# A change to a kernel

A Trainium2 kernel in raw Bass for eight cores. Each change is traced through the code before it is run; then its result is given, and at the end why.

## The inputs

From the reference program:

~~~python
D_MODEL = 1024
BATCH = 16
SEQ = 2048
DEPTH = 1
DEC_BATCH = 32
DEC_SEQ = 1
PAST_LEN = 16384
PAGE_SIZE = 128
POOL_WINDOWS = (2, 4, 8, 16)
POOL_GROUP = D_MODEL // 8
POOL_WIDTH = POOL_GROUP * len(POOL_WINDOWS)
POOL_STATE = max(POOL_WINDOWS) - 1
HEAD_DIM = 64
HEADS_PER_GROUP = 4
ATTN_GROUPS = ((128, 1), (512, 4), (2048, 16))
N_ATTN_GROUPS = len(ATTN_GROUPS)
GROUP_WIDTH = HEADS_PER_GROUP * HEAD_DIM
QKV_WIDTH = N_ATTN_GROUPS * 3 * GROUP_WIDTH
IN_WIDTH = POOL_WIDTH + QKV_WIDTH + 2 * D_MODEL
FFN_DIM = ((8 * D_MODEL // 3 + 127) // 128) * 128
ROPE_THETA = 10000.0
RMS_EPS = 1e-6
Q_BLOCK = 128
NEG_INF = -1e30
kernel_name = "hybrid_pool_dilated_attn_macaron_step"
def setup_inputs(seed: int = 0) -> dict:
    key = jax.random.key(seed)
    ks = iter(jax.random.split(key, 32))
    f32 = jnp.float32
    def nrm(shape, scale):
        return scale * jax.random.normal(next(ks), shape, f32)
    def gain(shape):
        return 1.0 + 0.02 * jax.random.normal(next(ks), shape, f32)
    kv_shape = lambda w: (DEPTH, DEC_BATCH, min(w, PAST_LEN), 2, HEADS_PER_GROUP, HEAD_DIM)
    return {
        'x_prompt': nrm((BATCH, SEQ, D_MODEL), 1.0),
        'x_sample': nrm((DEC_BATCH, DEC_SEQ, D_MODEL), 1.0),
        'state_pool': nrm((DEPTH, DEC_BATCH, POOL_STATE, POOL_WIDTH), 1.0),
        'cache_kv_w128': nrm(kv_shape(ATTN_GROUPS[0][0]), 1.0),
        'cache_kv_w512': nrm(kv_shape(ATTN_GROUPS[1][0]), 1.0),
        'cache_kv_w2048': nrm(kv_shape(ATTN_GROUPS[2][0]), 1.0),
        'norm_ffn1': gain((DEPTH, D_MODEL)),
        'ffn1_w_gate': nrm((DEPTH, D_MODEL, FFN_DIM), D_MODEL ** -0.5),
        'ffn1_w_up': nrm((DEPTH, D_MODEL, FFN_DIM), D_MODEL ** -0.5),
        'ffn1_w_down': nrm((DEPTH, FFN_DIM, D_MODEL), FFN_DIM ** -0.5),
        'norm_mix': gain((DEPTH, D_MODEL)),
        'w_in': nrm((DEPTH, D_MODEL, IN_WIDTH), D_MODEL ** -0.5),
        'w_pool_grp': nrm((DEPTH, len(POOL_WINDOWS), POOL_GROUP, POOL_GROUP), POOL_GROUP ** -0.5),
        'pool_scale': gain((DEPTH, POOL_WIDTH)),
        'w_pool_br': nrm((DEPTH, POOL_WIDTH, D_MODEL), POOL_WIDTH ** -0.5),
        'w_attn_br': nrm((DEPTH, GROUP_WIDTH, D_MODEL), GROUP_WIDTH ** -0.5),
        'w_o': nrm((DEPTH, D_MODEL, D_MODEL), D_MODEL ** -0.5),
        'norm_ffn2': gain((DEPTH, D_MODEL)),
        'ffn2_w_gate': nrm((DEPTH, D_MODEL, FFN_DIM), D_MODEL ** -0.5),
        'ffn2_w_up': nrm((DEPTH, D_MODEL, FFN_DIM), D_MODEL ** -0.5),
        'ffn2_w_down': nrm((DEPTH, FFN_DIM, D_MODEL), FFN_DIM ** -0.5),
        'norm_final': gain((D_MODEL,)),
    }
~~~

## The kernel

This version passes the check below. Parts that the changes do not touch are left out, as marked.

~~~python
import collections
import contextlib
import math
import numpy as np
import concourse.bass as bass
import concourse.mybir as mybir
from concourse.bass_utils import run_bass_kernel_spmd
F32 = mybir.dt.float32
BF16 = mybir.dt.bfloat16
AF = mybir.ActivationFunctionType
ALU = mybir.AluOpType
D = 1024
FF = 2816
NJ = FF // 128
T = 512
SEQ = 2048
NSEQ = 2
NTILE = SEQ // T
NPAIR = NSEQ * NTILE // 2
NS = 4
PAST = 16384
EPS = 1e-6
GROUPS = ((128, 1), (512, 4), (2048, 16))
PWIN = (2, 4, 8, 16)
NR = 16
# ... lines 26 to 36 left out
A, B, S = 0, 1, 2
class Points:
    def __init__(self, nc, es, known=None):
        self.nc, self.es, self.known = nc, es, known
        self.sems, self.count, self.noted, self.banks = {}, collections.Counter(), {}, {}
# ... lines 42 to 45 left out
    def inc(self, kind, *key, on=None, by=1):
        name = on or kind
        self.count[name] += by
        self.noted[(kind,) + key] = (name, self.count[name])
        return self.sem(name), by
    def same(self, kind, *key, to):
        self.noted[(kind,) + key] = self.noted[to]
    def at(self, kind, *key):
        if self.known is None:
            return self.sem("unknown"), 1
        name, value = self.known["points"][(kind,) + key]
        return self.sem(name), value
    def bank_of(self, *point):
        return 0 if self.known is None else self.known["banks"][point]
# ... lines 60 to 62 left out
    def wait_ge(self, sem, value):
        if self.passed.get(id(sem), 0) < value:
            self.eng.wait_ge(sem, value)
            self.passed[id(sem)] = value
class BankRing:
    def __init__(self, pts):
        self.pts, self.free, self.after = pts, collections.deque(range(8)), [None] * 8
# ... lines 70 to 72 left out
        before, self.after[b] = self.after[b], freed
        self.pts.banks[point] = b
        return b, before
    def take(self, point):
        b = self.free.popleft()
        self.pts.banks[point] = b
        return b, self.after[b]
    def give(self, b, freed):
        self.after[b] = freed
        self.free.append(b)
# ... lines 83 to 101 left out
    for _ in range(NPAIR):
        ffn(FF1)
        for _ in range(2):
            uses.extend((PRJ + i, 8) for i in PROJ_CHUNKS)
        for _ in range(2):
# ... lines 107 to 142 left out
def proj_steps(i):
    out = [(("u", i, g), 1.72) for g in range(4)] + ([(("pool_mm", A), 0.0)] if i == B else [])
    for g in range(3):
        out += [(("qkA", i, g, 0), 1.72), (("qkB", i, g, 0), 1.72)]
        out += [(("v", i, g, 0), 1.75), (("v", i, g, 1), 1.75)]
        out += [(("qkA", i, g, 1), 1.72), (("qkB", i, g, 1), 1.72)]
    return out
# ... lines 150 to 162 left out
    for c, g, which in units_of(t):
# ... lines 164 to 175 left out
def sample_steps():
    out = [(("s_mid",), 0.5)] + [(("s_self", h), 0.8) for h in range(4)] + [(("s_selfpv",), 2.4)]
    for b in range(NS):
        out += [(("s_sc", b), 2.4), (("s_pv", b), 2.4)]
    return out + [(("s_out",), 0.0)]
def main_steps():
    out = []
    for m in range(8):
        out += [(("gp", 0, m), 1.72), (("ga", 0, m), 3.0)]
    out.append((("pool_mm", 1), 0.0))
# ... lines 186 to 194 stand in the diff
    for m in range(8):
        out += [("gp", 1, m)] + ([("normA",)] if m == 0 else []) + [("ga", 1, m)] + ([("gs", m)] if p == 0 else [])
    for m in range(8):
# ... lines 198 to 204 stand in the diff
    pe, act, dve, pool, sp = Waiter(nc.tensor), Waiter(nc.scalar), Waiter(nc.vector), Waiter(nc.gpsimd), Waiter(nc.sync)
    din = lambda name, shape: nc.dram_tensor(name, list(shape), F32, kind="ExternalInput").ap()
    dout = lambda name, shape: nc.dram_tensor(name, list(shape), F32, kind="ExternalOutput").ap()
    x_d = din("x", [NSEQ, NTILE, 128, 8, T])
# ... lines 209 to 211 left out
    cache_d = [din("c%d" % w, [NS, w, 2, 256]) for (w, _) in GROUPS]
# ... lines 213 to 234 left out
    mem = Mem(nc, es)
# ... lines 236 to 241 left out
    ones = mem("ones", [128, 128], BF16)
# ... lines 243 to 250 left out
    ucarry = mem("ucarry", [128, 4, 15], F32)
    kT0 = mem("kT0", [128, 3, 2, T], BF16)
# ... lines 253 to 261 stand in the diff
    rstds = mem("rstds", [128, NS], F32)
    rope_s = mem("rope_s", [128, 2, NS], F32)
# ... lines 264 to 276 left out
    pself = [mem("pself%d" % h, [NS, 3, NS], BF16) for h in range(4)]
    attnTs = mem("attnTs", [128, 2, NS], BF16)
# ... lines 279 to 287 stand in the diff
    ffn = mem.layout(0, [("actTA", [128, NJ, T], BF16), ("actTB", [128, NJ, T], BF16), ("stmp0", [128, T], F32), ("stmp1", [128, T], F32)])
    ystg = [mem.layout(i * AB + 6 * T * 2, [("ystg", [128, 8, T], F32)])["ystg"] for i in range(2)]
    mix = mem.layout(0, [("uext%d" % g, [128, (NR + w - 1) * NI], F32) for g, w in enumerate(PWIN)]
                     + [("wtmp%d" % i, [128, (NR + 15) * NI], F32) for i in range(2)]
                     + [("pT", [128, 4, T], BF16), ("fx", [128, 64], F32), ("qT0", [128, 6, T], BF16), ("qT1", [128, 6, T], BF16),
                        ("poolT", [128, 4, T], BF16)]
                     + [("pbuf%d" % i, [128, T], BF16) for i in range(4)]
                     + [("attnT%d" % i, [128, 2, T], BF16) for i in range(2)] + [("rden", [128, T], F32), ("vnewb", [NS, 768], BF16)])
# ... lines 296 to 298 left out
    pbuf = [mix["pbuf%d" % i] for i in range(4)]
    qT, attnT = [mix["qT0"], mix["qT1"]], [mix["attnT0"], mix["attnT1"]]
    pT, fx, poolT, rden, vnewb = mix["pT"], mix["fx"], mix["poolT"], mix["rden"], mix["vnewb"]
    actT, stmp = [ffn["actTA"], ffn["actTB"], actTs], [ffn["stmp0"], ffn["stmp1"]]
    ps = [es.enter_context(nc.psum_tensor("ps%d" % i, [128, 512], F32)) for i in range(8)]
# ... lines 304 to 311 left out
    def tile_of(p, i):
        return p // 2, 2 * (p % 2) + i
# ... lines 314 to 320 left out
        p, which, sg = nk
# ... lines 322 to 350 left out
    def pe_program():
        mm = nc.tensor.matmul
        banks = BankRing(pts)
        norm_bank, waiting = {}, []
        def spin(n):
# ... lines 356 to 358 left out
            pe.wait_ge(*at("ones"))
# ... lines 360 to 368 left out
        def mean(nk, c):
# ... lines 370 to 372 left out
            mm(ps[norm_bank[nk]][:, 0:n], meanm[:], sq_buf(nk, c)[:, 0:n], start=c == 0, stop=c == 7).then_inc(*inc("mean", nk, c))
# ... lines 374 to 377 left out
        def dense8(point, freed, w, cc, h, n, normed):
# ... lines 379 to 381 left out
            for kc in range(8):
                pe.wait_ge(*at("scale", normed, kc))
# ... lines 384 to 404 left out
        def down(p, f, hooks):
# ... lines 406 to 411 left out
            for mp in range(4):
                for gi in range(2):
                    for m in (2 * mp, 2 * mp + 1):
                        for sg in group(p, gi):
# ... lines 416 to 430 left out
                            waiting.append(((p, n3, sg), m))
                for k in range(3):
                    same("wfree", L0 + 3 * mp + k, to=("down", p, f, group(p, 1)[-1], 2 * mp + 1))
        held, accum = {}, {}
# ... lines 435 to 444 left out
        def qkA(p, i, g, isk):
# ... lines 446 to 451 left out
            for kc in range(8):
                pe.wait_ge(*at("scale", (p, 1, i), kc))
# ... lines 454 to 465 left out
        def v(p, i, g, half):
            L = use_proj(p, i) + 3 + 3 * g
            pe.wait_ge(*at("w", L))
            b, before = banks.next(("v", p, i, g, half), ("vcopy", p, i, g, half))
            if before:
                pe.wait_ge(*at(*before))
            for bb in range(2):
                q = 2 * half + bb
                for kc in range(8):
                    pe.wait_ge(*at("scale", (p, 1, i), kc))
                    rows = hseg[i][:, kc, q:T:4] if g == 0 else hseg[i][:, kc, q * 128:(q + 1) * 128]
                    ins = mm(ps[b][:, bb * 256:(bb + 1) * 256], rows, wbuf(L)[:, kc, :], start=kc == 0, stop=kc == 7)
            ins.then_inc(*inc("v", p, i, g, half))
            last = ("v", p, i, g, half)
            if half and p == 0 and i == B:
                last = ("vs", g)
                b, before = banks.next(last, ("vscopy", g))
                if before:
                    pe.wait_ge(*at(*before))
                for kc in range(8):
                    pe.wait_ge(*at("scale", (p, 1, S), kc))
                    ins = mm(ps[b][0:NS, 0:256], hTs[:, kc, :], wbuf(L)[:, kc, :], start=kc == 0, stop=kc == 7)
                ins.then_inc(*inc("vs", g))
            if half:
                same("wfree", L, to=last)
# ... lines 491 to 500 left out
            return {"tile_position": (96, 0)} if h == 3 else {}
        def col(g, k):
            return slice(k, T, 4) if g == 0 else slice(k * 128, (k + 1) * 128)
        def sc(p, i, c, g, which):
            t = tile_of(p, i)[1]
            blocks = blocks_of(t, g, which)
# ... lines 507 to 514 left out
            for n, (uu, tt, ku) in enumerate(blocks):
                for ab in range(2):
                    for e in range(2):
                        h = 2 * c + e
                        rows = slice(32 * h, 32 * h + 32)
                        ins = mm(ps[bk[e]][:, uu * 128:(uu + 1) * 128], kTg[g][rows, tt % 3, ab, col(g, ku)], qT[i][rows, 2 * g + ab, col(g, uu)],
                                 start=ab == 0, stop=ab == 1, **tp(h))
                        if n == len(blocks) - 1 and ab == 1:
                            ins.then_inc(*inc("sc", p, i, c, g, which, e))
        def pv(p, i, c, g, which):
            t = tile_of(p, i)[1]
# ... lines 526 to 553 stand in the diff
            kr = 32 * (t + 1)
            if part == 0:
                held["sc2"] = []
                for e in range(2):
                    b, before = banks.take(("sc", p, i, c, 2, "all", e))
                    if before:
                        pe.wait_ge(*at(*before))
                    held["sc2"].append(b)
                pe.wait_ge(*at("q", p, i, 2))
                pe.wait_ge(*at("k", p, i, 2))
            for r in range(8 * part, 8 * part + 8):
                for ab in range(2):
                    for e in range(2):
                        h = 2 * c + e
                        rows = slice(32 * h, 32 * h + 32)
                        ins = mm(ps[held["sc2"][e]][0:kr, r * 32:(r + 1) * 32], kT2[rows, ab, r * 128:r * 128 + kr], qT[i][rows, 4 + ab, r * 32:(r + 1) * 32],
                                 start=ab == 0, stop=ab == 1, **tp(h))
                        if r == 15 and ab == 1:
                            ins.then_inc(*inc("sc", p, i, c, 2, "all", e))
            if part:
# ... lines 574 to 600 stand in the diff
            dense8(("gp", p, i, m), ("tanh0", p, i, m), wbuf(L), m % 2, hseg[i], T, (p, 1, i))
        def branches(p, i, m, n, pt, at_):
            L = use_gates(p, i) + 3 * (m // 2) + 2
            cs = slice(m % 2 * 128, (m % 2 + 1) * 128)
            pe.wait_ge(*at("w", L))
            b, before = banks.next(("bp", p, i, m), ("merge0", p, i, m))
            if before:
                pe.wait_ge(*at(*before))
            for kc in range(4):
                ins = mm(ps[b][:, 0:n], wbuf(L)[:, kc, cs], pt[:, kc, 0:n], start=kc == 0, stop=kc == 3)
            ins.then_inc(*inc("bp", p, i, m))
            b, before = banks.next(("ba", p, i, m), ("merge1", p, i, m))
            if before:
                pe.wait_ge(*at(*before))
            for kc in range(2):
                ins = mm(ps[b][:, 0:n], wbuf(L)[:, 4 + kc, cs], at_[:, kc, 0:n], start=kc == 0, stop=kc == 1)
            ins.then_inc(*inc("ba", p, i, m))
        def ga(p, i, m):
            L = use_gates(p, i) + 3 * (m // 2)
            pe.wait_ge(*at("w", L + 1))
            dense8(("ga", p, i, m), ("tanh1", p, i, m), wbuf(L + 1), m % 2, hseg[i], T, (p, 1, i))
# ... lines 622 to 628 stand in the diff
                    same("wfree", L + k, to=("ba", p, i, m))
        def gs(m):
# ... lines 631 to 648 left out
        def wo(p, i, m):
            L = use_gates(p, B if i == S else i) + 12 + m // 2
            n, src = (NS, mergedTs) if i == S else (T, mT)
# ... lines 652 to 665 left out
            waiting.append(((p, 2, i), m))
            if m % 2 and (i == A or p > 0 or i == S):
                same("wfree", L, to=("wo", p, i, m))
        def s_mid():
            for g in range(4):
# ... lines 671 to 674 left out
                mm(ps[b][:, 0:NS], wgrp[:, g, :], pTs[:, g, :], start=True, stop=True).then_inc(*inc("pms", g))
        NUM, DEN, SELF = 32, 36, 16
        hb = []
        def s_self(h):
            if h == 0:
# ... lines 680 to 686 left out
                for k in range(4):
                    mm(ps[hb[k]][:, :], zeros[0:1, 0:128], mask01[0:1, :, :, :].rearrange("p a b k -> p (a b k)"), start=True, stop=False,
                       skip_group_check=True)
            rows = slice(32 * h, 32 * h + 32)
# ... lines 691 to 697 left out
        def s_selfpv():
            pe.wait_ge(*at("vnewb"))
            for h in range(4):
                half = (h % 2) * 64
# ... lines 702 to 706 left out
        def s_sc(bb):
            pe.wait_ge(*at("kcs", bb))
            for h in range(4):
                rows = slice(32 * h, 32 * h + 32)
# ... lines 711 to 715 left out
        def s_pv(bb):
            pe.wait_ge(*at("vcs", bb))
            for h in range(4):
                half = (h % 2) * 64
# ... lines 720 to 725 left out
        def s_out():
            for h in range(4):
                banks.give(hb[h], ("attnsh", h))
        def normB(p):
# ... lines 730 to 831 left out
    def pbuf_of(p, i, c, g, which):
        k = units_of(tile_of(p, i)[1]).index((c, g, which))
        return (2 * (pbuf_base[(p, i)] + k)) % 4, (2 * (pbuf_base[(p, i)] + k) + 1) % 4
# ... lines 835 to 839 left out
    two_before = {x: all_units[k - 2] for k, x in enumerate(all_units) if k >= 2}
    def act_program():
# ... lines 842 to 860 left out
        def norm_head(nk):
# ... lines 862 to 864 left out
            if sg != S:
                if rstd_was[sg]:
                    act.wait_ge(*at("scale", rstd_was[sg], 7))
                rstd_was[sg] = nk
            f(out=r[:, 0:n], in_=ps[bank_of("norm", *nk)][:, 0:n], func=AF.Ln, bias=EPS, scale=1.0).then_inc(*inc("ln", *nk))
            act.wait_ge(*at("ln", *nk))
            f(out=r[:, 0:n], in_=r[:, 0:n], func=AF.Exp, scale=-0.5).then_inc(*inc("rstd", nk))
        stmp_was, stmp_n = {}, [0, 0]
        def silu(p, fi, sg, j):
# ... lines 874 to 886 left out
            f(out=out[:, 0:n], in_=ps[bank_of("gate", p, fi, sg, j)][:, 0:n], func=AF.Silu).then_inc(*inc("silu", p, fi, sg, j))
# ... lines 888 to 904 left out
        def u(p, i, g):
# ... lines 906 to 910 left out
            nc.scalar.copy(out=f_out, in_=ps[bank_of("u", p, i, g)][:, :].rearrange("p (r j c) -> p r j c", j=4, r=4)).then_inc(*inc("ucopy", p, i, g))
            if p == 0 and i == B:
                act.wait_ge(*at("us", g))
                nc.scalar.copy(out=unew[:, g, :], in_=ps[bank_of("us", g)][:, 0:NS]).then_inc(*inc("uscopy", g))
        def qkB(p, i, g, isk):
# ... lines 916 to 923 left out
            else:
                nc.scalar.copy(out=kTg[g][:, t % 3, :, :], in_=kf[:, :, :]).then_inc(*inc("k", p, i, g))
            nc.scalar.dma_start(out=kp_d[g][s, t if g == 2 else 0], in_=kf[:, :, :]).then_inc(*inc("kout", p, i, g, by=16))
        def v(p, i, g, half):
            s, t = tile_of(p, i)
            last = t == NTILE - 1
            vtok = mixx[(2 * p + 2) % 3]["vtok"]
            q0 = 2 * half
# ... lines 932 to 949 stand in the diff
                ins.then_inc(*inc("vcopy", p, i, g, half))
                if last and half:
                    act.wait_ge(*at("vcopy", p, i, g, half))
                    nc.scalar.dma_start(out=vp_d[1][s, 0], in_=vtok[:, :, :]).then_inc(*inc("vout", p, i, g, by=16, on="vout1"))
            else:
                if last:
# ... lines 956 to 970 stand in the diff
            nc.scalar.dma_start(out=vp_d[2][s, t], in_=mixx[(2 * p + 2) % 3]["vtok"][:, :, :]).then_inc(*inc("vout", p, i, 2, by=16, on="vout2"))
        def pool_mm(p, i):
            act.wait_ge(*at("pscale_half"))
            for g in range(4):
                act.wait_ge(*at("pm", p, i, g))
                nc.scalar.mul(poolT[:, g, :], ps[bank_of("pm", p, i, g)][:, :], pscale[:, g:g + 1]).then_inc(*inc("pscale", p, i, g))
        def exps(p, i, c, g, which):
            t = tile_of(p, i)[1]
            rows = 32 * (t + 1) if g == 2 else 128
# ... lines 980 to 983 left out
            was = two_before.get((p, i, c, g, which))
            for e in range(2):
                pb = pbuf[pbuf_of(p, i, c, g, which)[e]]
                act.wait_ge(*at("sc", p, i, c, g, which, e))
                if was:
# ... lines 989 to 1003 stand in the diff
            point = ("ga" if k else "gp", p, i, m)
# ... lines 1005 to 1012 left out
            f(out=gt[:, k, 0:n], in_=ps[bank_of(*point)][:, 0:n], func=AF.Tanh, scale=0.5).then_inc(*inc("tanh%d" % k, p, i, m))
        def s_mid():
            for g in range(4):
                act.wait_ge(*at("pms", g))
                nc.scalar.mul(poolTs[:, g, :], ps[bank_of("pms", g)][:, 0:NS], pscale[:, g:g + 1]).then_inc(*inc("pscales", g))
            act.wait_ge(*at("kfs"))
            nc.scalar.copy(out=kTs[:, :, :], in_=kfs[:, :, :]).then_inc(*inc("kTs"))
            act.wait_ge(*at("vscopy", 2))
            nc.scalar.copy(out=vnewb[:, :], in_=vnew[:, :]).then_inc(*inc("vnewb"))
# ... lines 1022 to 1030 left out
        def mixing(p):
            for step in mix_order(p):
# ... lines 1033 to 1035 left out
                elif what == "normB":
                    for sg in group(p, 1):
                        norm_head((p, 1, sg))
                    preload(AF.Exp)
                elif what == "qkB":
                    qkB(p, *a)
                    if a[1:] == (2, 1):
# ... lines 1043 to 1056 stand in the diff
                    tanh(p, *a, 1)
                elif what == "gs":
# ... lines 1059 to 1073 left out
        nc.scalar.copy(out=dummy[:, 3:4], in_=dummy[:, 2:3])
# ... lines 1075 to 1120 left out
    def dve_program():
        tt, stt = nc.vector.tensor_tensor, nc.vector.scalar_tensor_tensor
        def square(nk, c):
            p, which, sg = nk
            dve.wait_ge(*at("x", p, sg, c))
            was = sq_dve_was.get((c // 2) % 2)
            if was:
                dve.wait_ge(*at("mean", *was))
            sq_dve_was[(c // 2) % 2] = (nk, c)
            x = xseg(p, sg)
            tt(out=sq_buf(nk, c)[:, :], in0=x[:, c, :], in1=x[:, c, :], op=ALU.mult).then_inc(*inc("sq", nk, c, on="sq_dve"))
        sq_dve_was = {}
        def scale(nk, cs=range(8)):
# ... lines 1134 to 1146 left out
            for c in cs:
# ... lines 1148 to 1153 left out
                stt(out=out[:, c, 0:n], in0=x[:, c, 0:n], scalar=gains[:, which, c:c + 1], in1=rseg[sg][:, 0:n], op0=ALU.mult, op1=ALU.mult
                    ).then_inc(*inc("scale", nk, c))
        stmp_n = [0, 0]
        def mul(p, fi, sg, j):
            n = width[sg]
            if sg == S:
                src = stmps[j % 2]
            else:
                src = stmp[stmp_n[sg] % 2]
# ... lines 1163 to 1167 left out
            tt(out=actT[sg][:, j, 0:n], in0=src[:, 0:n], in1=ps[bank_of("up", p, fi, sg, j)][:, 0:n], op=ALU.mult).then_inc(*inc("mul", p, fi, sg, j))
# ... lines 1169 to 1188 left out
        def rotate(a, b, sg, t, outA, outB, keys, on=None):
            n = width[sg]
            cos, sin = ropeseg[sg][:, 0, 0:n], ropeseg[sg][:, 1, 0:n]
            pa, pb, ra, rb, out = keys
# ... lines 1193 to 1197 left out
            tt(out=t[:, 2, 0:n], in0=a, in1=sin, op=ALU.mult).then_inc(*inc(*ra))
            dve.wait_ge(*at(*pb))
            tt(out=t[:, 1, 0:n], in0=b, in1=sin, op=ALU.mult)
            tt(out=t[:, 3, 0:n], in0=b, in1=cos, op=ALU.mult).then_inc(*inc(*rb))
            dve.wait_ge(*at(*rb))
            tt(out=outA, in0=t[:, 0, 0:n], in1=t[:, 1, 0:n], op=ALU.subtract)
            tt(out=outB, in0=t[:, 2, 0:n], in1=t[:, 3, 0:n], op=ALU.add).then_inc(*inc(*out, on=on))
        kf_was, rotate_was = [None], [None, None]
        def qkB(p, i, g, isk):
# ... lines 1207 to 1221 left out
            if p == 0 and i == B:
                dve.wait_ge(*at("consts_s"))
                keys = (("qas", g, isk), ("qbs", g, isk), ("rope_as", g, isk), ("rope_bs", g, isk))
                out = kfs if isk else qTs
                rotate(ps[bank_of(*keys[0])][:, 0:NS], ps[bank_of(*keys[1])][:, 0:NS], S, rtmps, out[:, 2 * g, :], out[:, 2 * g + 1, :],
# ... lines 1227 to 1241 stand in the diff
            if g < 2:
                bl = blocks_of(t, g, which)
# ... lines 1244 to 1258 stand in the diff
            for k, point in ((0, ("bp", p, i, m)), (1, ("ba", p, i, m))):
                dve.wait_ge(*at("tanh%d" % k, p, i, m))
                dve.wait_ge(*at(*point))
                stt(out=gt[:, k, 0:n], in0=gt[:, k, 0:n], scalar=1.0, in1=ps[bank_of(*point)][:, 0:n], op0=ALU.add, op1=ALU.mult
# ... lines 1263 to 1267 left out
            tt(out=out[:, m, 0:n], in0=gt[:, 0, 0:n], in1=gt[:, 1, 0:n], op=ALU.add).then_inc(*inc("merge", p, i, m))
        def xadd(p, i, m):
            n, x = width[i], xseg(p, i)
            dve.wait_ge(*at("wo", p, i, m))
            tt(out=x[:, m, 0:n], in0=ps[bank_of("wo", p, i, m)][:, 0:n], in1=x[:, m, 0:n], op=ALU.add).then_inc(*inc("xadd", p, i, m))
        def s_mid():
# ... lines 1274 to 1279 left out
            tt(out=wsum[:, :, :], in0=wsum[:, :, :], in1=unew[:, :, :], op=ALU.add).then_inc(*inc("wsum"))
            dve.wait_ge(*at("wsum"))
            for g, w in enumerate(PWIN):
                stt(out=pTs[:, g, :], in0=wsum[:, g, :], scalar=1.0 / w, in1=unew[:, g, :], op0=ALU.mult, op1=ALU.subtract).then_inc(*inc("pTs", g))
# ... lines 1284 to 1288 left out
        def s_out():
            for h in range(4):
                hs = slice((h % 2) * 64, (h % 2) * 64 + 64)
                b = bank_of("hb", h)
                dve.wait_ge(*at("s_pv", NS - 1, h))
                nc.vector.reciprocal(out=rdens[hs, :], in_=ps[b][hs, 36:36 + NS]).then_inc(*inc("rdens", h))
                dve.wait_ge(*at("rdens", h))
                stt(out=attnTs[hs, h // 2, :], in0=ps[b][hs, 32:32 + NS], scalar=0.5, in1=rdens[hs, :], op0=ALU.mult, op1=ALU.mult
                    ).then_inc(*inc("attnsh", h))
            same("attns", to=("attnsh", 3))
        def mixing(p):
            for step in mix_order(p):
                what, a = step[0], step[1:]
                if what == "normB":
                    for sg in group(p, 1):
# ... lines 1304 to 1317 stand in the diff
                    gated(0, S, a[0])
                elif what == "wo":
# ... lines 1320 to 1322 left out
                elif what == "normA":
                    scale((p, 2, A))
# ... lines 1325 to 1331 left out
        nc.vector.memset(ones[:], 1.0).then_inc(*inc("ones"))
# ... lines 1333 to 1337 left out
        for p in range(NPAIR):
# ... lines 1339 to 1359 left out
            if p == 0:
                dve.wait_ge(*at("consts"))
                nc.vector.tensor_scalar(pscale[:], pscale[:], 0.5, 0.0, op0=ALU.mult, op1=ALU.add).then_inc(*inc("pscale_half"))
# ... lines 1363 to 1376 left out
    def pool_program():
        tt = nc.gpsimd.tensor_tensor
# ... lines 1379 to 1391 left out
        def pooling(p, i, g):
# ... lines 1393 to 1414 left out
            for step in range(g + 1):
# ... lines 1416 to 1418 left out
                tt(out=dst[:, lo:L], in0=cur[:, lo:L], in1=cur[:, lo - d:L - d], op=ALU.add).then_inc(*inc("wsums", p, i, g, step))
# ... lines 1420 to 1422 left out
            u0 = uext[g][:, c0:L]
            row = lambda ap: ap.rearrange("p (r c) -> p r c", c=NI)[:, :, 0]
            if t == 0:
                pool.wait_ge(*at("consts"))
                tt(out=fx[:, 0:16], in0=row(cur[:, c0:L]), in1=rcnt[:, g, :], op=ALU.mult).then_inc(*inc("fx", p, i, g))
                pool.wait_ge(*at("fx", p, i, g))
            nc.gpsimd.tensor_scalar(cur[:, c0:L], cur[:, c0:L], 1.0 / w, 0.0, op0=ALU.mult, op1=ALU.add).then_inc(*inc("wmean", p, i, g))
# ... lines 1430 to 1443 left out
        def copies():
            for g in (2, 1, 0):
                rows = GROUPS[g][0]
                for bb in range(NS):
                    src = cache_d[g][bb, 1:rows, :, :].rearrange("r t f -> (r t f)")
# ... lines 1449 to 1454 left out
                    for k in range(npc):
                        yield dst[k * pc:(k + 1) * pc].rearrange("(a c) -> a c", a=16), src[k * pc:(k + 1) * pc].rearrange("(a c) -> a c", a=16)
# ... lines 1457 to 1463 left out
        def sample_kc(bb):
# ... lines 1465 to 1470 stand in the diff
            nc.gpsimd.dma_start(out=vcb, in_=vcs_d[:, bb]).then_inc(*inc("vcs", bb, by=16))
        def y_out(p, sg):
            s, t = tile_of(p, sg)
            pool.wait_ge(*at("scale", (p, 3, sg), 7))
            nc.gpsimd.dma_start(out=y_d[s, t], in_=ystg[sg][:, :, :]).then_inc(*inc("y", p, sg, by=16, on="y%d" % sg))
        def mixing(p):
            done = {}
            for step in mix_order(p):
# ... lines 1479 to 1498 left out
                elif what == "s_selfpv":
                    sample_kc(0)
                    sample_vc(0)
# ... lines 1502 to 1507 stand in the diff
        pool.wait_ge(*at("x", 0, A, 4))
        load_to(4)
        nc.gpsimd.dma_start(out=mask01[:], in_=mask01_d[:, :, :, :]).then_inc(*inc("mask01a", by=16, on="consts_b"))
        nc.gpsimd.dma_start(out=mask2[:], in_=mask2_d[:, :]).then_inc(*inc("mask2a", by=16, on="consts_b"))
# ... lines 1512 to 1517 stand in the diff
                    if p > 1:
# ... lines 1519 to 1542 left out
    def sp_program():
# ... lines 1544 to 1560 left out
        def x_whole(p, sg, after=None):
# ... lines 1562 to 1571 left out
        def mixing(p):
            for step in mix_order(p):
# ... lines 1574 to 1585 left out
                elif what == "ropeB":
                    sp.wait_ge(*at("rope_b", p, A, 2, 1))
                    dma(out=rope[:], in_=rope_d[tile_of(p, B)[1]].rearrange("a p n -> p a n")).then_inc(*inc("rope", p, B, by=16))
                elif what == "s_mid":
# ... lines 1590 to 1594 left out
                    dma(out=vn_d[:, :], in_=vnew[:, :]).then_inc(*inc("vn", by=16))
# ... lines 1596 to 1608 left out
        for p in range(NPAIR):
            for gi, jp in gateup_order(p, 0):
                if p == 1 and gi == 0 and jp == 0:
                    sp.wait_ge(*at("scale", (0, 3, B), 7))
# ... lines 1613 to 1649 left out
def build():
    _, known = write_program(None)
# ... lines 1652 to 1654 left out
    for which in (0, 1):
# ... lines 1656 to 1667 left out
def _tok():
    col = np.arange(T)
    return NR * _run(col % NI) + 4 * ((col // NI) % 4) + col // 128
def _consts():
# ... lines 1672 to 1679 left out
    half = 32
# ... lines 1681 to 1695 left out
    def put(w, c0, r0=0, at=0, more=False):
# ... lines 1697 to 1750 left out
def assemble(results):
# ... lines 1752 to 1758 left out
    for g, (w, _) in enumerate(GROUPS):
# ... lines 1760 to 1768 left out
        kvp.append(np.stack([k_, v_], axis=2).reshape(16, min(w, SEQ), 2, 4, 64)[None])
# ... lines 1770 to 1774 left out
    for g, (w, _) in enumerate(GROUPS):
        new = np.stack([kn[:, g], vn[:, g]], axis=1)[:, None]
# ... lines 1777 to 1783 left out
~~~

## The check

Each version is built for the chip and then run in the instruction-level simulator with its race detector on. The run must end, and the outputs must be finite and agree with the reference within bounds. A version can fail by a data race, a semaphore race, a deadlock, NaN or inf, wrong values, a read of memory that it has not written, or a refusal by the build. The simulator fills memory that was never written with NaN and refuses most reads of bytes that still belong to an earlier tile.

## Change 1, to the kernel above

~~~diff
--- before.py
+++ after.py
@@ -186,9 +186,10 @@
     return out + [(("wo", 0, m), 1.72) for m in range(8)]
 def mix_order(p):
     tA = 2 * (p % 2)
-    out = [s for s, _ in proj_steps(A)[:2]] + [("normB",)] + [s for s, _ in proj_steps(A)[2:]] + [("ropeB",)]
+    out = [s for s, _ in proj_steps(A)[:2]] + [("normB",)] + [s for s, _ in proj_steps(A)[2:]] + [("ropeB",), ("v2", A)]
     attn_A, attn_B = attn_steps(A, tA), attn_steps(B, tA + 1)
     out += list(merge(proj_steps(B), 38.0, attn_A, 21.5 if tA else 19.0))
+    out.append(("v2", B))
     if p == 0:
         attn_B = attn_B + sample_steps()
     out += list(merge(main_steps(), 52.0, attn_B, 21.5 + (24.0 if p == 0 else 0.0)))
@@ -198,7 +199,7 @@
         out += [("wo", 1, m)] + ([("wos", m)] if p == 0 else [])
     return out
 def write_program(known):
-    nc = bass.Bass("TRN2", target_bir_lowering=False)
+    nc = bass.Bass("TRN2", target_bir_lowering=False, dynamic_dma_scratch_size=4096)
     es = contextlib.ExitStack()
     pts = Points(nc, es, known)
     inc, at, same, bank_of = pts.inc, pts.at, pts.same, pts.bank_of
@@ -253,9 +254,16 @@
     kT1 = mem("kT1", [128, 3, 2, T], BF16)
     kT2 = mem("kT2", [128, 2, NTILE * T], BF16)
     kTg = (kT0, kT1, kT2)
-    V0 = mem("V0", [128, 9, 256], BF16)
-    V1 = mem("V1", [128, 3, 4, 256], BF16)
-    V2 = mem("V2", [128, 16, 256], BF16)
+    V0 = mem("V0", [128, 9, 384], BF16)
+    V1 = mem("V1", [128, 12, 384], BF16)
+    V2 = mem("V2", [128, 16, 384], BF16)
+    V = (V0, V1, V2)
+    def v_heads(blocks):
+        return blocks.rearrange("p b (c x d) -> p b c x d", c=2, x=3)[:, :, :, 0:3:2, :]
+    def v_ones(blocks):
+        return blocks.rearrange("p b (c x d) -> p b c x d", c=2, x=3)[:, :, :, 1, :]
+    def heads(blocks):
+        return blocks.rearrange("p b (c x d) -> p b c x d", c=2, x=2)
     ring = [mem("w%d" % i, [128, 8, 256], BF16) for i in range(NRING)]
     xs = mem("xTs", [128, 8, NS], F32)
     hTs = mem("hTs", [128, 8, NS], BF16)
@@ -279,9 +287,9 @@
     rdens = mem("rdens", [128, NS], F32)
     mergedTs = mem("mergedTs", [128, 8, NS], BF16)
     gts = mem("gts", [128, 2, NS], F32)
-    vnew = V2[64:64 + NS, 0:6, :].rearrange("p a c -> p (a c)").bitcast(F32)
+    vnew = mem("vnew", [NS, 768], F32)
     kcb = [k[:, 2, :, :].rearrange("p a n -> p (a n)")[:, 0:768].rearrange("p (g a k) -> p g a k", g=3, a=2) for k in (kT0, kT1)]
-    vcb = V1[:, 2, :, :].rearrange("p a n -> p (a n)")[:, 0:768].rearrange("p (g c) -> p g c", g=3)
+    vcb = V1[:, 8:10, :].rearrange("p a n -> p (a n)").rearrange("p (g c) -> p g c", g=3)
     XB, AB = 8 * T * 4, NJ * T * 2
     mixx = [mem.layout(i * XB, [("rtmp", [128, 4, T], F32), ("kf", [128, 2, T], F32), ("vtok", [128, 4, 256], F32)]) for i in range(3)]
     xb = [mem("xT%d" % i, [128, 8, T], F32) for i in range(3)]
@@ -526,28 +534,19 @@
             blocks = blocks_of(t, g, which)
             new = g == 0 and which == "cur"
             if new:
-                for what in ("num", "den"):
-                    b, before = banks.take((what, p, i, c))
+                for e in range(2):
+                    accum[e], before = banks.take(("acc", p, i, c, e))
                     if before:
                         pe.wait_ge(*at(*before))
-                    accum[what] = b
-            num, den = accum["num"], accum["den"]
             pb = [pbuf[x] for x in pbuf_of(p, i, c, g, which)]
+            pe.wait_ge(*at("vones_again" if p else "vones"))
             for half in range(2):
                 pe.wait_ge(*at("vcopy", p, i, g, half))
             for e in range(2):
                 pe.wait_ge(*at("mask", p, i, c, g, which, e))
-            for n, (uu, tt, ku) in enumerate(blocks):
-                vv = V0[:, (4 * tt + ku) % 9, :] if g == 0 else V1[:, tt % 3, ku, :]
-                for e in range(2):
-                    h = 2 * c + e
-                    mm(ps[num][64 * e:64 * e + 64, col(g, uu)], vv[:, h * 64:(h + 1) * 64], pb[e][:, uu * 128:(uu + 1) * 128],
-                       start=new and n == 0, stop=False, skip_group_check=True)
-            u0, u1 = blocks[0][0], blocks[-1][0] + 1
-            for e in range(2):
-                d = ps[den][64 * e:64 * e + 64, :].rearrange("p (i u) -> p u i" if g == 0 else "p (u i) -> p u i", u=4)[:, u0:u1, :]
-                ins = mm(d, ones[:, 0:64], pb[e][:, u0 * 128:u1 * 128].rearrange("p (u i) -> p u i", i=128), start=new, stop=False,
-                         skip_group_check=True)
+                for n, (uu, tt, ku) in enumerate(blocks):
+                    ins = mm(ps[accum[e]][:, col(g, uu)], V[g][:, (4 * tt + ku) % 9 if g == 0 else tt % 3 * 4 + ku, 192 * c + 64 * e:192 * c + 64 * e + 128],
+                             pb[e][:, uu * 128:(uu + 1) * 128], start=new and n == 0, stop=False, skip_group_check=True)
             ins.then_inc(*inc("pv", p, i, c, g, which))
         def sc2(p, i, c, part):
             t = tile_of(p, i)[1]
@@ -574,27 +573,20 @@
                 for e, b in enumerate(held.pop("sc2")):
                     banks.give(b, ("exp", p, i, c, 2, "all", e))
         def pv2(p, i, c, part):
-            t = tile_of(p, i)[1]
-            kr = 32 * (t + 1)
-            num, den = accum["num"], accum["den"]
             pb = [pbuf[x] for x in pbuf_of(p, i, c, 2, "all")]
-            for half in range(2):
-                pe.wait_ge(*at("vcopy", p, i, 2, half))
-                pe.wait_ge(*at("v2act", p, i, half))
-                pe.wait_ge(*at("v2dve", p, i, half))
-            for e in range(2):
-                pe.wait_ge(*at("mask", p, i, c, 2, "all", e))
-            for r in range(8 * part, 8 * part + 8):
-                for e in range(2):
-                    h = 2 * c + e
-                    mm(ps[num][64 * e:64 * e + 64, r * 32:(r + 1) * 32], V2[0:kr, r, h * 64:(h + 1) * 64], pb[e][0:kr, r * 32:(r + 1) * 32],
-                       start=False, stop=False, skip_group_check=True)
+            pe.wait_ge(*at("v2act", p, i))
+            pe.wait_ge(*at("v2dve", p, i))
+            if tile_of(p, i)[1] < NTILE - 1:
+                pe.wait_ge(*at("norows", p, i, c))
+            e = part
+            pe.wait_ge(*at("mask", p, i, c, 2, "all", e))
+            for r in range(NR):
+                ins = mm(ps[accum[e]][:, r * 32:(r + 1) * 32], V2[:, r, 192 * c + 64 * e:192 * c + 64 * e + 128], pb[e][:, r * 32:(r + 1) * 32],
+                         start=False, stop=False, skip_group_check=True)
+            ins.then_inc(*inc("pv2", p, i, c, e))
+            banks.give(accum[e], ("attn", p, i, c, e))
             if part:
-                for e in range(2):
-                    ins = mm(ps[den][64 * e:64 * e + 64, :], ones[0:kr, 0:64], pb[e][0:kr, :], start=False, stop=False, skip_group_check=True)
-                ins.then_inc(*inc("pv", p, i, c, 2, "all"))
-                banks.give(den, ("rden_ln", p, i, c))
-                banks.give(num, ("attn", p, i, c))
+                same("pv", p, i, c, 2, "all", to=("pv2", p, i, c, 1))
         def gp(p, i, m):
             L = use_gates(p, i) + 3 * (m // 2)
             pe.wait_ge(*at("w", L))
@@ -622,7 +614,8 @@
             for g in range(4):
                 pe.wait_ge(*at("pscale", p, i, g))
             for c in range(2):
-                pe.wait_ge(*at("attn", p, i, c))
+                for e in range(2):
+                    pe.wait_ge(*at("attn", p, i, c, e))
             branches(p, i, m, T, poolT, attnT[i])
             if m % 2 and not (p == 0 and i == B):
                 for k in range(3):
@@ -932,18 +925,19 @@
             act.wait_ge(*at("v", p, i, g, half))
             src = ps[bank_of("v", p, i, g, half)][:, :].rearrange("p (q c) -> p q c", c=256)
             if g == 0:
-                nc.scalar.copy(out=V0[:, (4 * t + q0) % 9, :], in_=src[:, 0, :])
-                ins = nc.scalar.copy(out=V0[:, (4 * t + q0 + 1) % 9, :], in_=src[:, 1, :])
+                for q in range(2):
+                    b = (4 * t + q0 + q) % 9
+                    ins = nc.scalar.copy(out=v_heads(V0[:, b:b + 1, :]), in_=heads(src[:, q:q + 1, :]))
                 if last and half:
                     act.wait_ge(*at("vout", p, i - 1, 2))
-                    act.wait_ge(*at("v2dve", p, i - 1, 1))
+                    act.wait_ge(*at("v2dve", p, i - 1))
                     ins = nc.scalar.copy(out=vtok[:, 0, :], in_=src[:, 1, :])
                 ins.then_inc(*inc("vcopy", p, i, g, half))
                 if last and half:
                     act.wait_ge(*at("vcopy", p, i, g, half))
                     nc.scalar.dma_start(out=vp_d[0][s, 0], in_=vtok[:, 0:1, :]).then_inc(*inc("vout", p, i, g, by=16, on="vout0"))
             elif g == 1:
-                ins = nc.scalar.copy(out=V1[:, t % 3, q0:q0 + 2, :], in_=src)
+                ins = nc.scalar.copy(out=v_heads(V1[:, t % 3 * 4 + q0:t % 3 * 4 + q0 + 2, :]), in_=heads(src))
                 if last:
                     act.wait_ge(*at("vout", p, i, 0))
                     ins = nc.scalar.copy(out=vtok[:, q0:q0 + 2, :], in_=src)
@@ -956,15 +950,26 @@
                     act.wait_ge(*at("vout", p, i, 1))
                 elif i == B:
                     act.wait_ge(*at("vout", p, A, 2))
-                    act.wait_ge(*at("v2dve", p, A, 1))
+                    act.wait_ge(*at("v2dve", p, A))
                 nc.scalar.copy(out=vtok[:, q0:q0 + 2, :], in_=src).then_inc(*inc("vcopy", p, i, g, half))
-                act.wait_ge(*at("vcopy", p, i, g, half))
-                for j in (1, 3):
-                    ins = nc.scalar.copy(out=V2[32 * t:32 * t + 32, 4 * q0 + j:4 * q0 + j + 5:4, :], in_=vtok[32 * j:32 * j + 32, q0:q0 + 2, :])
-                ins.then_inc(*inc("v2act", p, i, half))
             if half and p == 0 and i == B:
                 act.wait_ge(*at("vs", g))
                 nc.scalar.copy(out=vnew[:, g * 256:(g + 1) * 256], in_=ps[bank_of("vs", g)][0:NS, 0:256]).then_inc(*inc("vscopy", g))
+        def v2(p, i):
+            t = tile_of(p, i)[1]
+            vtok = mixx[(2 * p + 2) % 3]["vtok"]
+            if v2_was[0]:
+                act.wait_ge(*at("pv", *v2_was[0], 1, 2, "all"))
+            else:
+                act.wait_ge(*at("v2zero"))
+            v2_was[0] = (p, i)
+            act.wait_ge(*at("vcopy", p, i, 2, 1))
+            for q in (0, 2):
+                for j in (1, 3):
+                    ins = nc.scalar.copy(out=v_heads(V2[32 * t:32 * t + 32, 4 * q + j:4 * q + j + 5:4, :]),
+                                         in_=heads(vtok[32 * j:32 * j + 32, q:q + 2, :]))
+            ins.then_inc(*inc("v2act", p, i))
+        v2_was = [None]
         def vout(p, i):
             s, t = tile_of(p, i)
             act.wait_ge(*at("vcopy", p, i, 2, 1))
@@ -989,15 +994,16 @@
                     act.wait_ge(*at("pv", *was))
                 f(out=pb[0:rows, c0:c1], in_=ps[bank_of("sc", p, i, c, g, which, e)][0:rows, c0:c1], func=AF.Exp, scale=0.125
                   ).then_inc(*inc("exp", p, i, c, g, which, e))
-        rden_was = [None]
-        def dens(p, i, c):
-            act.wait_ge(*at("pv", p, i, c, 2, "all"))
-            if rden_was[0]:
-                act.wait_ge(*at(*rden_was[0]))
-            rden_was[0] = ("attn", p, i, c)
-            f(out=rden[:, :], in_=ps[bank_of("den", p, i, c)][:, :], func=AF.Ln).then_inc(*inc("rden_ln", p, i, c))
-            act.wait_ge(*at("rden_ln", p, i, c))
-            f(out=rden[:, :], in_=rden[:, :], func=AF.Exp, scale=-1.0).then_inc(*inc("rden", p, i, c))
+        rden_was = [None, None]
+        def dens(p, i, c, e):
+            act.wait_ge(*at("pv2", p, i, c, e))
+            if rden_was[e]:
+                act.wait_ge(*at(*rden_was[e]))
+            rden_was[e] = ("attn", p, i, c, e)
+            r = rden[64 * e:64 * e + 64, :]
+            f(out=r, in_=ps[bank_of("acc", p, i, c, e)][64 - 64 * e:128 - 64 * e, :], func=AF.Ln).then_inc(*inc("rden_ln", p, i, c, e))
+            act.wait_ge(*at("rden_ln", p, i, c, e))
+            f(out=r, in_=r, func=AF.Exp, scale=-1.0).then_inc(*inc("rden", p, i, c, e))
         def tanh(p, i, m, k):
             n = width[i]
             gt = gts if i == S else mixx[(2 * p + 2) % 3]["kf"]
@@ -1043,14 +1049,16 @@
                         vout(p, a[0])
                 elif what == "v":
                     v(p, *a)
+                elif what == "v2":
+                    v2(p, *a)
                 elif what == "pool_mm":
                     pool_mm(p, *a)
                 elif what == "sc":
                     exps(p, *a)
                 elif what == "sc2" and a[2]:
                     exps(p, a[0], a[1], 2, "all")
-                elif what == "pv2" and a[2]:
-                    dens(p, a[0], a[1])
+                elif what == "pv2":
+                    dens(p, *a)
                 elif what == "gp":
                     tanh(p, *a, 0)
                 elif what == "ga":
@@ -1227,15 +1235,21 @@
                        keys + (("kqs", g, isk),))
                 if g == 2:
                     same("kfs" if isk else "qs", to=("kqs", 2, isk))
-        def v(p, i, g, half):
-            if g < 2:
-                return
+        def v2(p, i):
             t = tile_of(p, i)[1]
-            vtok, q0 = mixx[(2 * p + 2) % 3]["vtok"], 2 * half
-            dve.wait_ge(*at("vcopy", p, i, 2, half))
-            for j in (0, 2):
-                ins = nc.vector.tensor_copy(out=V2[32 * t:32 * t + 32, 4 * q0 + j:4 * q0 + j + 5:4, :], in_=vtok[32 * j:32 * j + 32, q0:q0 + 2, :])
-            ins.then_inc(*inc("v2dve", p, i, half))
+            vtok = mixx[(2 * p + 2) % 3]["vtok"]
+            if v2_was[0]:
+                dve.wait_ge(*at("pv", *v2_was[0], 1, 2, "all"))
+            else:
+                dve.wait_ge(*at("v2zero"))
+            v2_was[0] = (p, i)
+            dve.wait_ge(*at("vcopy", p, i, 2, 1))
+            for q in (0, 2):
+                for j in (0, 2):
+                    ins = nc.vector.tensor_copy(out=v_heads(V2[32 * t:32 * t + 32, 4 * q + j:4 * q + j + 5:4, :]),
+                                                in_=heads(vtok[32 * j:32 * j + 32, q:q + 2, :]))
+            ins.then_inc(*inc("v2dve", p, i))
+        v2_was = [None]
         def masks(p, i, c, g, which):
             t = tile_of(p, i)[1]
             dve.wait_ge(*at("mask01"))
@@ -1244,15 +1258,24 @@
                 rows, c0, c1, m = slice(0, 128), bl[0][0] * 128, (bl[-1][0] + 1) * 128, mask01[:, g, 0 if which == "prev" else 1, :]
             else:
                 rows, c0, c1, m = slice(32 * t, 32 * t + 32), 0, T, mask2[32 * t:32 * t + 32, :]
+                if t < NTILE - 1:
+                    was = two_before.get((p, i, c, g, which))
+                    if was:
+                        dve.wait_ge(*at("pv", *was))
+                    for x in pbuf_of(p, i, c, g, which):
+                        for r0, r1 in ((32, 64), (64, 128), (96, 128))[t:max(t + 1, 2)]:
+                            ins = nc.vector.memset(pbuf[x][r0:r1, :], 0.0)
+                    ins.then_inc(*inc("norows", p, i, c))
             for e in range(2):
                 pb = pbuf[pbuf_of(p, i, c, g, which)[e]]
                 dve.wait_ge(*at("exp", p, i, c, g, which, e))
                 x = pb[rows, c0:c1].rearrange("p (u c) -> p u c", c=m.shape[-1])
                 tt(out=x, in0=x, in1=m.unsqueeze(1).broadcast_to(list(x.shape)), op=ALU.mult).then_inc(*inc("mask", p, i, c, g, which, e))
-        def attn_out(p, i, c):
-            dve.wait_ge(*at("rden", p, i, c))
-            stt(out=attnT[i][:, c, :], in0=ps[bank_of("num", p, i, c)][:, :], scalar=0.5, in1=rden[:, :], op0=ALU.mult, op1=ALU.mult
-                ).then_inc(*inc("attn", p, i, c))
+        def attn_out(p, i, c, e):
+            rows = slice(64 * e, 64 * e + 64)
+            dve.wait_ge(*at("rden", p, i, c, e))
+            stt(out=attnT[i][rows, c, :], in0=ps[bank_of("acc", p, i, c, e)][rows, :], scalar=0.5, in1=rden[rows, :], op0=ALU.mult, op1=ALU.mult
+                ).then_inc(*inc("attn", p, i, c, e))
         def gated(p, i, m):
             n = width[i]
             gt, out = (gts, mergedTs) if i == S else (mixx[(2 * p + 2) % 3]["kf"], mT)
@@ -1304,14 +1327,14 @@
                         scale((p, 1, sg))
                 elif what == "qkB":
                     qkB(p, *a)
-                elif what == "v":
-                    v(p, *a)
+                elif what == "v2":
+                    v2(p, *a)
                 elif what == "sc":
                     masks(p, *a)
                 elif what == "sc2" and a[2]:
                     masks(p, a[0], a[1], 2, "all")
-                elif what == "pv2" and a[2]:
-                    attn_out(p, a[0], a[1])
+                elif what == "pv2":
+                    attn_out(p, *a)
                 elif what == "ga":
                     gated(p, *a)
                 elif what == "gs":
@@ -1465,6 +1488,9 @@
             if bb >= 2:
                 pool.wait_ge(*at("s_sc", bb - 2, 3))
             nc.gpsimd.dma_start(out=kcb[bb % 2], in_=kcs_d[:, bb]).then_inc(*inc("kcs", bb, by=16, on="kcs%d" % (bb % 2)))
+        def sample_ones():
+            pool.wait_ge(*at("s_pv", NS - 1, 3))
+            nc.gpsimd.memset(v_ones(V1[:, 8:10, :]), 1.0).then_inc(*inc("vones_again"))
         def sample_vc(bb):
             if bb:
                 pool.wait_ge(*at("s_pv", bb - 1, 3))
@@ -1502,6 +1528,8 @@
                     sample_kc(1)
                 elif what == "s_pv" and a[0] + 1 < NS:
                     sample_vc(a[0] + 1)
+                elif what == "s_out":
+                    sample_ones()
                 elif what == "s_sc" and a[0] + 2 < NS:
                     sample_kc(a[0] + 2)
         load_to(2)
@@ -1512,6 +1540,13 @@
         nc.gpsimd.dma_start(out=wgrp[:], in_=wgrp_d[:, :, :]).then_inc(*inc("wgrp", by=16, on="consts_b"))
         same("mask01", to=("wgrp",))
         load_to(NRING)
+        nc.gpsimd.memset(V2[32:64, :, :], 0.0)
+        nc.gpsimd.memset(V2[64:128, :, :], 0.0).then_inc(*inc("v2zero0"))
+        pool.wait_ge(*at("v2zero0"))
+        for blocks in V:
+            ins = nc.gpsimd.memset(v_ones(blocks[:, :, :]), 1.0)
+        ins.then_inc(*inc("v2zero"))
+        same("vones", to=("v2zero",))
         for p in range(NPAIR):
             for gi, jp in gateup_order(p, 0):
                 if p and gi == 0 and jp == 0:
~~~

### Trace

1. Hunks in diff order.
 - `mix_order`: adds `("v2", A)` after `ropeB` and `("v2", B)` after the first merge.
 - `nc`: `dynamic_dma_scratch_size=4096`.
 - V0, V1, V2: rows of 384 columns; views `v_heads`, `v_ones`, `heads`.
 - `vnew`: its own [NS,768] F32 buffer; `vcb` in V1 blocks 8 and 9.
 - `pv`, `pv2`: banks `acc` per e; 128-column stationary; `pv2` reads all 128 rows.
 - - `ga`: waits on `attn` per c, e.
 - ACT `v`, `v2`, `dens`; DVE `v2`, `masks` (memsets, `norows`), `attn_out`; the dispatchers.
 - Pool: `sample_ones`, initial memsets, `v2zero0`, `v2zero`, `vones`, `vones_again`.

2. Space. V0 grows 9·128·2 = 2304 B, V1 12·128·2 = 3072, V2 16·128·2 = 4096, `vnew` 768·4 = 3072: 12544 B per partition. The Trainium skill puts the DMA-descriptor scratch at 16 KiB; setting it to 4096 returns 12288. Net growth is 256 B. The full sum needs left-out `mem` lines and cannot be formed.

3. Does the smaller scratch break a Pool DMA? The printed destinations are row-contiguous: `vcb` is 768 adjacent columns, and `kcb` the first 768 of 1024. No single printed transfer shows thousands of short runs. The skill warns of descriptor overflow but gives no count for 4096 B, so some risk remains.

4. Column layout. `(c x d)` with c=2, x=3, d=64 puts head 2c at 192c, ones at 192c+64, head 2c+1 at 192c+128. For e=0 the stationary is columns 192c..192c+127: output rows 0..63 numerator, 64..127 denominator. For e=1 it starts at 192c+64: rows 0..63 denominator, 64..127 numerator. `dens` reads rows `64 - 64 * e:128 - 64 * e`, so 64..127 and then 0..63, and writes rden rows 64e. `attn_out` reads rows 64e of both. All agree, and `attnT` keeps head 2c+e at rows 64e.

5. Operands. V2's output view has strides 1536, 192, 128, 1 with counts 2, 2, 2, 64: four free dims besides the partition. The skill describes a 4-D tensor layout with a separate channel count, so it fits. V1's first two dims merge (384 = 2·192). The `stt` has one PSUM input; its SBUF input starts at the same partition. Memsets start at 32 (32 rows), 64 (64 rows), 96 (32 rows).

6. Accumulation. `start=new and n == 0` occurs once for each bank, since each e has its own. It clears the bits of the whole bank in all four quadrants; the other `cur` blocks overwrite where bits are clear, and later units add. `pv2` has start=False into the same bank. The former two-groups-in-one-bank arrangement is gone.

7. Does `pv2` meet unwritten rows? At t=0, kr=32. The slice `[t:max(t+1,2)]` gives (32,64),(64,128); t=1 gives (64,128); t=2 gives (96,128); t=3 makes none and PE skips `norows`. Exp writes rows 0..32(t+1)-1, so pb is full each time. V2 rows 32..127 are zeroed before use, rows 0..31 get heads at t=0, and ones fill all 128. In the second sequence stale V2 rows are finite and meet zero weights. No NaN enters.

8. Is the memset of pbuf ordered? It waits on `pv` of `two_before`, the last reader of those two buffers out of four; that `pv` waited on the mask, which waited on exp. ACT exp then writes other rows. PE waits for `norows`, then `mask` e. `two_before` is set at function level, so DVE sees it. Because ACT waits for the same `pv` before exp, this DVE wait adds no cycle.

9. V2 overwriting. With full-row reads, `v2(p,B)` must follow A's last `pv2`. Both engines wait `at("pv", *v2_was[0], 1, 2, "all")`, which `same` maps to `pv2` with e=1, c=1. PE issues this inside the merge preceding `("v2", B)`. A's `v2` waits on B of the earlier pair. At p=0, A waits on `v2zero`. PE waits on `v2act` and `v2dve`. For the last tile the chain repeats. No hole.

10. vtok reuse. B's copies wait `v2dve`, p, A. DVE `v2(A)` needs only `vcopy` of A and the earlier `pv`, so ACT waiting on it closes no cycle. B's vtok must live until after attn_A; the x load reusing that region is left out. The later merges depend on `pv2`, hence on `v2act` and `v2dve`, and use `kf` in the same region.

11. Ones. At p=0 the tiles are 0 and 1: V1 blocks 0..7, so `vcb` in 8, 9 is unread by attention. `sample_vc` overwrites ones there; `sample_ones` waits on the last `s_pv` head and restores them; pairs p≥1 wait `vones_again`. Is the first `vcs` DMA ordered behind the initial memset? `sample_vc(0)` has no printed wait, but ACT waits `v2zero` in `v2(0,A)` before B's `ucopy`, and Pool's pooling of B uses those data; its wait itself is left out. The memset is also thousands of instructions earlier, though distance alone orders nothing.

12. ACT's V0 copies run without waiting on `vones`: heads and ones are disjoint bytes, and PE waits for both. The V2 zeroing overlaps `v_ones`, and `pool.wait_ge(*at("v2zero0"))` orders it. The un-incremented memsets before each increment sit on per-core FIFO, and completion needs all eight cores.

13. Banks. `give(accum[e], ("attn", p, i, c, e))` returns e=0 at part 0. A later taker waits for `attn` e=0, which needs ACT `dens` and DVE `attn_out` in that same step. ACT then reads a different bank from the one PE fills for e=1. rden halves are guarded by `rden_was[e]`; Ln then Exp has its wait.

14. Names. `v2act`, `v2dve`, `attn` changed keys; every printed user changed with them. `vnew` is written by `vscopy` before `vnewb` and `vn_d`. PE's dispatch of the new `v2` step is left out; `ropeB`, an SP step, already shares that list.

15. Forecast. The riskiest new access is the full-row `pv2` read of pbuf and V2, closed by `norows`, `mask`, `v2act`, `v2dve` and the zero memset. Remaining doubts are the 256 B growth, the 4096 B scratch and left-out dispatch lines; no printed line fails, so a pass is the likelier outcome.

Verdict before the run: it passes the check (chance of passing: 77 in 100).

### Result

The version passed the check. It also gave the right result on a Trainium2 chip.

## Why change 1 passed

A near version failed with a data race:

~~~text
RaceCondition: Single-core race (core 0)
WRITE(sb_V2_27) without proper synchronization with prior op READ(sb_V2_27) which is PE instruction #2516, but this WRITE is only synchronized with PE instructions through #2514.
Prior Instruction I-2980 :  PE Matmult out=[dt.float32@ps1_set+32:[[512, 128], [1, 32]]] in=[dt.bfloat16@sb_pbuf3_105_set+32:[[512, 128], [1, 32]], dt.bfloat16@sb_V2_27_set+640:[[6144, 128], [1, 128]]] start_tensor_calc=False stop_tensor_calc=False tile_size=(128, 128) tile_position=(0, 0) 
[cut]
~~~

From that version to this one (the hunks that bear on the fault; 4 others are left out):

~~~diff
--- before.py
+++ after.py
@@ -187,7 +187,8 @@
 def mix_order(p):
     tA = 2 * (p % 2)
-    out = [s for s, _ in proj_steps(A)[:2]] + [("normB",)] + [s for s, _ in proj_steps(A)[2:]] + [("ropeB",)]
+    out = [s for s, _ in proj_steps(A)[:2]] + [("normB",)] + [s for s, _ in proj_steps(A)[2:]] + [("ropeB",), ("v2", A)]
     attn_A, attn_B = attn_steps(A, tA), attn_steps(B, tA + 1)
     out += list(merge(proj_steps(B), 38.0, attn_A, 21.5 if tA else 19.0))
+    out.append(("v2", B))
     if p == 0:
         attn_B = attn_B + sample_steps()
@@ -952,14 +951,24 @@
                 elif i == B:
                     act.wait_ge(*at("vout", p, A, 2))
-                    act.wait_ge(*at("v2dve", p, A, 1))
+                    act.wait_ge(*at("v2dve", p, A))
                 nc.scalar.copy(out=vtok[:, q0:q0 + 2, :], in_=src).then_inc(*inc("vcopy", p, i, g, half))
-                act.wait_ge(*at("vcopy", p, i, g, half))
-                act.wait_ge(*at("v2zero"))
-                for j in (1, 3):
-                    ins = nc.scalar.copy(out=v_heads(V2[32 * t:32 * t + 32, 4 * q0 + j:4 * q0 + j + 5:4, :]), in_=heads(vtok[32 * j:32 * j + 32, q0:q0 + 2, :]))
-                ins.then_inc(*inc("v2act", p, i, half))
             if half and p == 0 and i == B:
                 act.wait_ge(*at("vs", g))
                 nc.scalar.copy(out=vnew[:, g * 256:(g + 1) * 256], in_=ps[bank_of("vs", g)][0:NS, 0:256]).then_inc(*inc("vscopy", g))
+        def v2(p, i):
+            t = tile_of(p, i)[1]
+            vtok = mixx[(2 * p + 2) % 3]["vtok"]
+            if v2_was[0]:
+                act.wait_ge(*at("pv", *v2_was[0], 1, 2, "all"))
+            else:
+                act.wait_ge(*at("v2zero"))
+            v2_was[0] = (p, i)
+            act.wait_ge(*at("vcopy", p, i, 2, 1))
+            for q in (0, 2):
+                for j in (1, 3):
+                    ins = nc.scalar.copy(out=v_heads(V2[32 * t:32 * t + 32, 4 * q + j:4 * q + j + 5:4, :]),
+                                         in_=heads(vtok[32 * j:32 * j + 32, q:q + 2, :]))
+            ins.then_inc(*inc("v2act", p, i))
+        v2_was = [None]
         def vout(p, i):
             s, t = tile_of(p, i)
@@ -1225,14 +1236,19 @@
                 if g == 2:
                     same("kfs" if isk else "qs", to=("kqs", 2, isk))
-        def v(p, i, g, half):
-            if g < 2:
-                return
+        def v2(p, i):
             t = tile_of(p, i)[1]
-            vtok, q0 = mixx[(2 * p + 2) % 3]["vtok"], 2 * half
-            dve.wait_ge(*at("vcopy", p, i, 2, half))
-            dve.wait_ge(*at("v2zero"))
-            for j in (0, 2):
-                ins = nc.vector.tensor_copy(out=v_heads(V2[32 * t:32 * t + 32, 4 * q0 + j:4 * q0 + j + 5:4, :]), in_=heads(vtok[32 * j:32 * j + 32, q0:q0 + 2, :]))
-            ins.then_inc(*inc("v2dve", p, i, half))
+            vtok = mixx[(2 * p + 2) % 3]["vtok"]
+            if v2_was[0]:
+                dve.wait_ge(*at("pv", *v2_was[0], 1, 2, "all"))
+            else:
+                dve.wait_ge(*at("v2zero"))
+            v2_was[0] = (p, i)
+            dve.wait_ge(*at("vcopy", p, i, 2, 1))
+            for q in (0, 2):
+                for j in (0, 2):
+                    ins = nc.vector.tensor_copy(out=v_heads(V2[32 * t:32 * t + 32, 4 * q + j:4 * q + j + 5:4, :]),
+                                                in_=heads(vtok[32 * j:32 * j + 32, q:q + 2, :]))
+            ins.then_inc(*inc("v2dve", p, i))
+        v2_was = [None]
         def masks(p, i, c, g, which):
             t = tile_of(p, i)[1]
~~~

The change is easiest to break where `pv2` starts to read all 128 rows: `V2[:, r, 192 * c + 64 * e:...]`. The passing kernel read `V2[0:kr, ...]`, while tile B's copies wrote rows `32 * t:32 * t + 32` from kr upward, so A's reads and B's writes in a pair were disjoint. Full rows make them overlap.

What keeps it right is that B's copies come after A's last `pv2`: `wait_ge(*at("pv", *v2_was[0], 1, 2, "all"))` on both ACT and DVE states it, though ACT has already waited for that `pv2` in `dens`, and DVE for the `rden` that follows it. `same(...)` ties that point to `pv2` with c=1, e=1. `("v2", B)` is placed after the merge that holds attn_A.

The near version copied inside `v`, behind only `vcopy` and `v2zero`. Its message names a PE read of `sb_V2_27` at +640 over 128 partitions: 384 + 192 + 64, so r=1, c=1, e=1. The WRITE was ordered only through #2514, not #2516. The message as printed does not name the writer or the tile, but the code narrows it: after the initial memsets only ACT's `j` = 1 copies write block 1, and ACT's `dens` waits for every `pv2` of a pair before the next pair's copies. So the write is ACT's copy for B during A's last `pv2`. The rule, that another engine's overwrite must wait for the matmul's read, comes from the message.

In such a pair the overwritten rows meet zeroed `pbuf` rows, so wrong values are doubtful. The near version on a chip: not run.

The trace in hindsight. The forecast was right, and by the right cause. Step 9 decided it: it asks for B's `v2` to follow A's last `pv2`, exactly what the near version lacked. Steps 4, 7 and 8 rightly close the layout and the zeroed rows. 

The growth recounts as 2304 + 3072 + 4096 + 3072 = 12544, less 12288, which is 256 bytes. The result settles the open doubts on space, the 4096-byte scratch and the unprinted dispatch. Step 11 rested on a left-out pooling wait, and its "thousands of instructions earlier" is a guess; step 10 left the x load open and step 14 the PE dispatch. Step 15's closing list omits the `v2_was` wait that step 9 had found.

To carry over. When a matmul's read is widened from the rows filled so far to all 128 rows, check that every later write into the added rows waits for the last such read, even where those rows are multiplied by zero.
